# A change to a kernel

A Trainium2 kernel in Tile. Each change is traced through the code before it is run; then its result is given, and at the end why.

## The inputs

From the reference program:

~~~python
D_MODEL = 1024
BATCH = 1
SEQ = 1024
DEPTH = 1
MIX_WIDTH = 512
N_BRANCH = 4
MLA_HEADS = 8
QK_NOPE = 64
QK_ROPE = 32
V_HEAD = 64
Q_LORA = 384
KV_LORA = 256
ROPE_THETA = 10000.0
Q_BLOCK = 128
POOL_WINDOWS = (2, 4, 8, 16)
POOL_GROUP = MIX_WIDTH // 4
SSD_HEADS = 8
SSD_HEADDIM = 64
SSD_GROUPS = 2
SSD_STATE = 64
SSD_CHUNK = 128
CONV_WIDTH = 4
SSD_XBC = SSD_HEADS * SSD_HEADDIM + 2 * SSD_GROUPS * SSD_STATE
LRU_BLOCKS = 8
LRU_BLOCK = MIX_WIDTH // LRU_BLOCKS
LRU_C = 8.0
D_FF = 4 * D_MODEL
PLE_DIM = 256
EPS = 1e-6
SPLIT_SIZES = (Q_LORA, KV_LORA, QK_ROPE,
               MIX_WIDTH,
               MIX_WIDTH, SSD_XBC, SSD_HEADS,
               MIX_WIDTH, MIX_WIDTH,
               N_BRANCH * D_MODEL)
IN_COLS = sum(SPLIT_SIZES)
GRID_W = 64
CTX_LEN = 256
CHUNK = 64
GLA_HEADS = 4
GLA_DK = 64
GLA_DV = 128
GLA_GATE_RANK = 16
GLA_GATE_TAU = 16.0
RET_HEADS = 4
RET_DK = 128
RET_DV = 128
RET_GAMMA_EXP0 = 5
ROPE_BASE = 10000.0
N_EXPERTS = 16
EXPERT_FF = 1408
def setup_inputs(seed=0):
    out = dict(first_inputs(seed))
    for name, value in second_inputs(seed + 1).items():
        if name != "x":
            out[name + "_2"] = value
    return out
def setup_inputs(seed=0):
    import zlib
    import numpy as np
    out = dict(_drawn_inputs(seed))
    spreads = {}
    factors = {'q_norm': 8.0,
     'kv_norm': 8.0,
     'ssd_conv_b': 7.222,
     'lru_conv_b': 3.253,
     'lru_b_a': 64.0,
     'lru_b_i': 64.0,
     'g_ple': 7.845,
     'norm1_w_2': 4.745,
     'gla_gate_b_2': 5.283,
     'gla_norm_w_2': 8.0,
     'ret_norm_w_2': 8.0,
     'norm2_w_2': 6.914}
    for name, (base, spread) in spreads.items():
        noise = np.random.default_rng([zlib.crc32(name.encode()), seed]).standard_normal(out[name].shape)
        drawn = base * np.exp(spread * noise) if base else spread * noise
        out[name] = jnp.asarray(drawn.astype(out[name].dtype))
    for name, factor in factors.items():
        out[name] = (out[name] * factor).astype(out[name].dtype)
    return out
~~~

## The kernel

This version passes the check below. Parts that the changes do not touch are left out, as marked.

~~~python
import math
from contextlib import ExitStack
import numpy as np
import concourse.bass as bass
import concourse.tile as tile
from concourse import mybir
from concourse.bass import ds, ts
from concourse.masks import make_identity
F32 = mybir.dt.float32
F32R = mybir.dt.float32r
BF16 = mybir.dt.bfloat16
I32 = mybir.dt.int32
# ... lines 13 to 21 left out
D = 1024
# ... lines 23 to 27 left out
def emit(tc, I, out, dbg=None):
# ... lines 29 to 32 left out
    const = top.enter_context(tc.tile_pool(name="const", bufs=1))
    dram = top.enter_context(tc.tile_pool(name="dram", bufs=1, space=DRAM))
    bank = {}
    pstack = ExitStack()
    def psum_layout(mm, ax):
        pstack.close()
        bank.update(pool=pstack.enter_context(tc.tile_pool(name="psum", bufs=1, space=PSUM)), mm=mm, ax=ax)
# ... lines 40 to 73 left out
    def split(hi, lo, src, scale=None):
        S.activation(hi, src, AF.Copy, scale=1.0 if scale is None else scale)
        if scale is None:
            V.tensor_sub(lo, src, hi.bitcast(F32))
        else:
            V.scalar_tensor_tensor(lo, src, scale, hi.bitcast(F32), op0=OP.mult, op1=OP.subtract)
# ... lines 80 to 95 left out
    def norm_tile(x, dst, c, row, pool, bufs=2, add=None):
# ... lines 97 to 104 left out
    def bcast_row(pool, src, n, name, bufs=None):
# ... lines 106 to 116 left out
        with tc.tile_pool(name="parp", bufs=1) as pp:
# ... lines 118 to 150 left out
    hh = hs_.enter_context(tc.tile_pool(name="hh", bufs=2))
    wst = ExitStack()
    wp = wst.enter_context(tc.tile_pool(name="wst", bufs=2))
# ... lines 154 to 160 left out
    def fetch_segs(srcs, kt, n):
        hi = wp.tile([128, kt, n], F32R, name="w_hi", tag="wh", bufs=2)
        lo = wp.tile([128, kt, n], F32R, name="w_lo", tag="wl", bufs=2)
        kh = (kt + 1) // 2
        for a in range(0, kt, kh):
# ... lines 166 to 171 left out
            split(hi[:, a:b], lo[:, a:b], r[:, :b - a])
        return hi, lo
# ... lines 174 to 194 left out
    with tc.tile_pool(name="xin", bufs=1) as xp:
# ... lines 196 to 204 left out
        with tc.tile_pool(name="lru", bufs=1) as lp:
# ... lines 206 to 252 left out
        with tc.tile_pool(name="pool", bufs=1) as pp:
# ... lines 254 to 287 left out
        with tc.tile_pool(name="krdt", bufs=1) as kp:
# ... lines 289 to 296 left out
        with tc.tile_pool(name="ssd", bufs=1) as sp:
# ... lines 298 to 415 left out
    def mla():
        with tc.tile_pool(name="mla", bufs=1) as mp, ExitStack() as ctx2:
# ... lines 418 to 449 left out
            np_ = nst.enter_context(tc.tile_pool(name="mlan", bufs=1))
# ... lines 451 to 475 left out
            mp2 = ctx2.enter_context(tc.tile_pool(name="mla2", bufs=1))
# ... lines 477 to 481 left out
            for hg in range(4):
# ... lines 483 to 537 left out
                for s, (i, h) in enumerate(steps):
# ... lines 539 to 546 left out
                    for b in range(0, n, 512):
# ... lines 548 to 556 left out
                        pTs.append(pT)
# ... lines 558 to 563 left out
                    if h == 1:
# ... lines 565 to 569 left out
                        if hg == 3 and i == 3:
                            queue.append(merge_ahead0())
# ... lines 572 to 626 left out
    gp = early.enter_context(tc.tile_pool(name="gst", bufs=1))
# ... lines 628 to 659 left out
    queue.append(gates(gp))
    queue.append(merge_ahead())
# ... lines 662 to 665 left out
    ep = early.enter_context(tc.tile_pool(name="early", bufs=1))
# ... lines 667 to 671 left out
    xrp = fst.enter_context(tc.tile_pool(name="xres", bufs=1, side="right"))
    xres = xrp.tile([128, NT, D], F32, name="xres")
    nrm = fst.enter_context(tc.tile_pool(name="nrm", bufs=1, side="right"))
# ... lines 675 to 679 left out
    with tc.tile_pool(name="merge", bufs=1) as mg:
# ... lines 681 to 717 left out
    for n in ("c_2", "c_ctx_2"):
        t = pm_vec(I[n], n)
        S.activation(t, t, AF.Silu)
        cvec.append(t)
    with tc.tile_pool(name="ff", bufs=1) as fp:
        queue.append(ada(fp))
# ... lines 724 to 776 left out
    dump("x2", xres.rearrange("p i d -> p (i d)"))
# ... lines 778 to 790 left out
    with tc.tile_pool(name="ple", bufs=1) as pl:
# ... lines 792 to 866 left out
    wp = wst.enter_context(tc.tile_pool(name="wst2", bufs=1))
# ... lines 868 to 905 left out
    spool = sm.enter_context(tc.tile_pool(name="small2", bufs=1, side="right"))
# ... lines 907 to 929 left out
    def context():
        with tc.tile_pool(name="ctxh", bufs=1) as hp, ExitStack() as inner:
# ... lines 932 to 939 left out
            cp = inner.enter_context(tc.tile_pool(name="ctx", bufs=1))
# ... lines 941 to 1058 left out
        with tc.tile_pool(name="rrope", bufs=1) as ap:
# ... lines 1060 to 1090 left out
        with tc.tile_pool(name="gtmp", bufs=1) as tp:
# ... lines 1092 to 1108 left out
        with tc.tile_pool(name=f"gla{pr}", bufs=1) as g2:
# ... lines 1110 to 1216 left out
    def retention():
        oT = None
        with tc.tile_pool(name="ret", bufs=1) as rp:
# ... lines 1220 to 1280 left out
            def scores(h, x):
                qT, kT, rv = x
                scs = []
                for g in range(2):
# ... lines 1285 to 1291 left out
                    scs.append(sc)
# ... lines 1293 to 1339 left out
    with tc.tile_pool(name="gla", bufs=1) as gp:
# ... lines 1341 to 1386 left out
        pjp = pj.enter_context(tc.tile_pool(name="proj", bufs=1, side="right"))
# ... lines 1388 to 1390 left out
        queue.append(projections(pjp, cosT, sinT))
# ... lines 1392 to 1403 left out
    rt = fin.enter_context(tc.tile_pool(name="route", bufs=1, side="right"))
# ... lines 1405 to 1408 left out
    rq = rst_.enter_context(tc.tile_pool(name="topk", bufs=1, side="right"))
    x1st = ExitStack()
    rp = x1st.enter_context(tc.tile_pool(name="rout", bufs=1, side="right"))
# ... lines 1412 to 1430 left out
    slot = rt.tile([128, 128], BF16, name="t_io")
    G.iota(slot, pattern=[[1, 128]], base=1, channel_multiplier=0, allow_small_or_imprecise_dtypes=True)
# ... lines 1433 to 1442 left out
    with tc.tile_pool(name="wrt", bufs=1) as tp:
# ... lines 1444 to 1484 left out
    for h in range(2):
        x1 = [rp.tile([128, D], F32, name="x1", bufs=5) for _ in range(4)]
        ss = rp.tile([128, 4, 4], F32, name="q_ss", bufs=2)
        for i in range(4):
            SP.dma_start(x1[i], xfd[h * 512 + i * 128:h * 512 + (i + 1) * 128, :])
        rs = rp.tile([128, 4], F32, name="q_rs", bufs=2)
        def rstd(i):
            r = rs[:, i:i + 1]
            V.tensor_reduce(r, ss[:, i], axis=AX.X, op=OP.add)
            rstd_of(r, r, D)
        wait = []
        for c in range(4):
            w = ahead.pop(0) if ahead else wo(c)
            def part(p, i, k0, k1):
                mm3(p, oT[h], w, k1 - k0, lambda t, k: t[:, k0 + k, i * 128:(i + 1) * 128],
                    lambda t, k: t[:, k0 + k, :], start=k0 == 0, stop=k1 == KD)
            ps = [ps_mm()[:, :256] for _ in range(4)] if h == 0 and c == 0 else None
            if ps:
                for i in range(4):
                    part(ps[i], i, 0, KD - 1)
            for i in range(4):
                if ps:
                    p = ps[i]
                    part(p, i, KD - 1, KD)
                else:
                    p = ps_mm()[:, :256]
                    part(p, i, 0, KD)
                t = rp.tile([128, 256], F32, name="o_t", bufs=3)
                V.tensor_mul(t, p, m2[:, c * 256:(c + 1) * 256])
                xr = x1[i][:, c * 256:(c + 1) * 256]
                (V if c == 3 and h else G).tensor_add(xr, xr, t)
                S.activation(t, xr, AF.Square, accum_out=ss[:, i, c:c + 1])
                wait.append(route(h, i, c, xr))
                if len(wait) > 3:
                    next(wait.pop(0))
                if len(wait) > 2:
                    next(wait[0])
                if c == 3:
                    rstd(i)
                    if h == 0 or i < 3:
                        finish(x1[i], rs[:, i:i + 1], h * 4 + i)
        for _ in range(2):
            for q in wait:
                next(q, None)
        if h == 0:
            mod_row(rp, 0, 5, "m5", dst=m5)
        amod, bmod = rt.tile([128, KD], F32, name="t_am"), rt.tile([128, KD], F32, name="t_bm")
        am = rt.tile([128, 3, KD], F32, name="t_mm")
        for t, src, r in ((am[:, 0], I["b_ada_2"], 4), (amod, modd, 4), (am[:, 1], I["norm2_w_2"], 0),
                          (am[:, 2], I["b_ada_2"], 3), (bmod, modd, 3)):
            SP.dma_start(t, raw(src, r * D, [[KD, 128], [1, KD]]))
        V.tensor_add(amod, amod, am[:, 0])
        V.scalar_tensor_tensor(amod, amod, 1.0, am[:, 1], op0=OP.add, op1=OP.mult)
        V.tensor_add(bmod, bmod, am[:, 2])
        l = lg[:, h * 4:h * 4 + 4]
        V.tensor_mul(l, l, rs[:, :, None].to_broadcast([128, 4, 16]))
        V.tensor_add(l, l, lb[:, None, :].to_broadcast([128, 4, 16]))
    af = rq.tile([128, NT, 16], F32, name="q_af")
    sm_ = rq.tile([128, NT], F32, name="q_sm")
    B = lambda t: t[:, :, None].to_broadcast([128, NT, 16])
    V.tensor_reduce(sm_, lg, axis=AX.X, op=OP.max)
    V.tensor_sub(af, lg, B(sm_))
    S.activation(af, af, AF.Exp)
    V.tensor_reduce(sm_, af, axis=AX.X, op=OP.add)
    V.reciprocal(sm_, sm_)
    V.tensor_mul(af, af, B(sm_))
    afr = rq.tile([128, NT, 16, 8], F32, name="q_afr")
    V.tensor_copy(afr, af[:, :, :, None].to_broadcast([128, NT, 16, 8]))
    aR = rq.tile([128, T], F32, name="q_aR")
    for h in range(2):
        p = ps_ax("q_at")
        for i in range(4):
            P.transpose(p[:, i * 128:(i + 1) * 128], afr[:, h * 4 + i].rearrange("p a b -> p (a b)"), ident)
        if h:
            V.tensor_copy(aR[:, H5(h)], p)
        else:
            S.activation(aR[:, H5(h)], p, AF.Copy)
    finish(x1[3], rs[:, 3:4], 7)
    x1st.close()
    wst.close()
    hs_.close()
    psum_layout(6, 2)
# ... lines 1567 to 1587 stand in the diff
        P.matmul(ps, x[0][:, k], w[0][:, c0:c1], start=k == 0, stop=False)
        P.matmul(ps, x[0][:, k], w[1][:, c0:c1], start=False, stop=False)
        P.matmul(ps, x[1][:, k], w[0][:, c0:c1], start=False, stop=k == last)
    tau = rq.tile([128, 1], I32, name="q_tau")
    G.memset(tau, 0)
    junk = rq.tile([128, T], F32, name="q_junk")
    thr = jk[:, 0:1]
    for d in range(10):
        cnt = rq.tile([128, 1], F32, name="q_cnt", bufs=2)
        dg = rq.tile([128, 1], I32, name="q_dg", bufs=2)
        V.tensor_scalar(junk, aR, thr.bitcast(F32), None, op0=OP.is_ge, op1=OP.add, accum_out=cnt)
        if d < 9:
            tj = rq.tile([128, 1], I32, name="q_tj", bufs=2)
            V.tensor_tensor(tj, tau, jk[:, d + 1:d + 2], op=OP.bitwise_or)
        V.tensor_scalar(cnt, cnt, 127.5, None, op0=OP.is_ge)
        p = ps_ax("q_dgp")
        P.matmul(p[:, 0:1], bo.rearrange("p a b -> p (a b)"), cnt, start=True, stop=True)
        V.tensor_scalar(dg, p[:, 0:1], 1.0, float(1 << (27 - 3 * d)), op0=OP.subtract, op1=OP.mult)
        if d < 9:
            thr = rq.tile([128, 1], I32, name="q_thr", bufs=2)
            V.tensor_tensor(thr, tj, dg, op=OP.bitwise_or)
        V.tensor_tensor(tau, tau, dg, op=OP.bitwise_or)
    p = ps_ax("q_tr")
    P.transpose(p[:, 0:128], tau.bitcast(F32).to_broadcast([128, 128]), ident)
    tb = p[:, 0:128:8][:, :, None].to_broadcast([128, 16, NT])
    m = rq.tile([128, 2, 16, NT], BF16, name="q_m")
    av = af.rearrange("p i e -> p e i")
    V.tensor_tensor(m[:, 0], av, tb, op=OP.is_gt)
    V.tensor_tensor(m[:, 1], av, tb, op=OP.is_equal)
    run = rq.tile([128, 2, 16, NT], BF16, name="q_run")
    flat = lambda t: t.rearrange("p e i -> p (e i)")
    for x in range(2):
        V.tensor_tensor_scan(flat(run[:, x]), flat(reset), flat(m[:, x]), 0.0, op0=OP.mult, op1=OP.add)
    all_ = rq.tile([128, 16, NT], BF16, name="q_all")
    V.tensor_copy(all_, run[:, 0, :, NT - 1:NT].to_broadcast([128, 16, NT]))
    p = ps_ax("q_rk")
    p4 = p[:, 0:256].rearrange("p (x e i) -> p x e i", x=2, e=16)
    for x in range(2):
        o = p[:, x * 128:(x + 1) * 128]
        P.matmul(o, onesb, flat(run[:, x]), start=True, stop=False)
        P.matmul(o, tri1, flat(m[:, x]), start=False, stop=x == 0)
        if x:
            P.matmul(o, onesb, flat(all_), start=False, stop=True)
    u = rq.tile([128, 2, 16, NT], F32, name="q_u")
    V.tensor_mul(u, m, p4)
    V.tensor_add(pos, u[:, 0], u[:, 1])
    a3 = rq.tile([128, 2, NT, 16], F32, name="q_a3")
    V.tensor_copy(vals[:, :, :, 2], af)
    V.tensor_sub(a3[:, 0], af, vals[:, :, :, 2])
    V.tensor_copy(vals[:, :, :, 3], a3[:, 0])
    V.tensor_sub(a3[:, 1], a3[:, 0], vals[:, :, :, 3])
    V.tensor_copy(vals[:, :, :, 4], a3[:, 1])
    def hot(e):
        ohs = []
        for b in range(0, NT, 4):
            oh = mq.tile([128, 4, 128], BF16, name="t_oh", bufs=2)
            V.tensor_tensor(oh, slot[:, None, :].to_broadcast([128, 4, 128]),
                            pos[:, e, b:b + 4, None].to_broadcast([128, 4, 128]), op=OP.is_equal)
            ohs.append(oh)
        return ohs
    def choose(e, ohs):
        p = ps_ax("q_ch")
        for i in range(NT):
            P.matmul(p[:, 0:5], ohs[i // 4][:, i % 4], vals[:, i, e], start=i == 0, stop=i == NT - 1)
        V.tensor_scalar(idx[:, e:e + 1], p[:, 0:1], p[:, 1:2], None, op0=OP.add)
        V.tensor_reduce(gat[:, e:e + 1], p[:, 2:5], axis=AX.X, op=OP.add)
    rst_.close()
    mq = moe.enter_context(tc.tile_pool(name="moe2", bufs=1))
    def gather(e):
        xe = mq.tile([128, D], F32, name="e_x", bufs=1)
        G.indirect_dma_start(out=xe, out_offset=None, in_=h2d,
                             in_offset=bass.IndirectOffsetOnAxis(ap=idx[:, e:e + 1], axis=0))
        return xe
    def turn_x(xe):
        x = (mq.tile([128, KD, 128], F32R, name="e_xh", bufs=2), mq.tile([128, KD, 128], F32R, name="e_xl", bufs=2))
        for b in range(2):
            p = ps_ax("e_xt")
            for j in range(4):
                P.transpose(p[:, j * 128:(j + 1) * 128], xe[:, b * 4 + j::8], ident)
            f = lambda t: t[:, b * 4:b * 4 + 4].rearrange("p j t -> p (j t)")
            t = mq.tile([128, 4, 128], F32, name="e_t", bufs=1)
            V.tensor_mul(t, p.rearrange("p (j t) -> p j t", j=4),
                         amod[:, b * 4:b * 4 + 4, None].to_broadcast([128, 4, 128]))
            G.tensor_add(t, t, bmod[:, b * 4:b * 4 + 4, None].to_broadcast([128, 4, 128]))
            split(f(x[0]), f(x[1]), t.rearrange("p j t -> p (j t)"))
        return x
    def wide(e, which, x, act):
        acc = [ps_mm() for _ in CH]
        src = (I["w_exp_gate_2"], I["w_exp_up_2"])[which][0, e].rearrange("(p j) n -> p (j n)", j=KD)
        for a, n, w in pieces(src, KD * 1408, 1408):
            for (c0, c1), p in zip(CH, acc):
                mmk(p[:, :c1 - c0], x, a // 1408, w, c0, c1, KD - 1)
        for (c0, c1), p in zip(CH, acc):
            if which == 0:
                S.activation(act[:, c0:c1], p[:, :c1 - c0], AF.Silu)
            else:
                V.tensor_mul(act[:, c0:c1], act[:, c0:c1], p[:, :c1 - c0])
    def turn_act(act):
        aT = (mq.tile([128, FFT, 128], F32R, name="e_ah", bufs=1), mq.tile([128, FFT, 128], F32R, name="e_al", bufs=1))
        for b in range(0, FFT, 4):
            n = min(4, FFT - b)
            p = ps_ax("e_at")
            for j in range(n):
                P.transpose(p[:, j * 128:(j + 1) * 128], act[:, b + j::FFT], ident)
            f = lambda t: t[:, b:b + n].rearrange("p j t -> p (j t)")
            split(f(aT[0]), f(aT[1]), p[:, :n * 128])
        return aT
    def down(e, aT):
        acc = [ps_mm() for _ in range(2)]
        src = I["w_exp_down_2"][0, e].rearrange("(p j) n -> p (j n)", j=FFT)
        for a, n, w in pieces(src, FFT * D, 1536):
            for c in range(0, n, 512):
                k, half_ = divmod((a + c) // 512, 2)
                mmk(acc[half_], aT, k, w, c, c + 512, FFT - 1)
        ye = mq.tile([128, D], F32, name="e_y", bufs=1)
        for c, p in enumerate(acc):
            V.scalar_tensor_tensor(ye[:, H5(c)], p, gat[:, e:e + 1], m5[:, H5(c)], op0=OP.mult, op1=OP.mult)
        if e == 15:
            return ye
        G.indirect_dma_start(out=xacc, out_offset=bass.IndirectOffsetOnAxis(ap=idx[:, e:e + 1], axis=0),
                             in_=ye, in_offset=None, compute_op=OP.add)
    def slots_tokens(e):
        o = mq.tile([128, KD, 128], F32R, name="e_ot", tag="e_xh", bufs=2)
        for b in range(0, NT, 4):
            oh = mq.tile([128, 4, 128], F32, name="e_oh", tag="e_t", bufs=1)
            V.tensor_tensor(oh, slot[:, None, :].to_broadcast([128, 4, 128]),
                            pos[:, e, b:b + 4, None].to_broadcast([128, 4, 128]), op=OP.is_equal)
            p = ps_ax("e_op")
            for j in range(4):
                P.transpose(p[:, j * 128:(j + 1) * 128], oh[:, j], ident)
            S.activation(o[:, b:b + 4].rearrange("p j t -> p (j t)"), p, AF.Copy)
        return o
# ... lines 1720 to 1726 stand in the diff
        yh = mq.tile([128, D], F32R, name="y_hi", tag="e_xl", bufs=2)
        yl = mq.tile([128, 1408], F32R, name="y_lo", tag="e_ah", bufs=1)[:, :D]
        for c in range(2):
            split(yh[:, H5(c)], yl[:, H5(c)], ye[:, H5(c)])
        jk = mq.tile([128, 1408], F32, name="z_j", tag="e_act", bufs=1)[:, :D]
        for i in range(NT):
            for c in range(2):
                p = ps_mm()
                P.matmul(p, o[:, i], yh[:, H5(c)], start=True, stop=False)
                P.matmul(p, o[:, i], yl[:, H5(c)], start=False, stop=True)
                V.tensor_add(x2[i][:, H5(c)], x2[i][:, H5(c)], p)
            ssq = mq.tile([128, 1], F32, name="z_ssq", bufs=8)
            S.activation(jk, x2[i], AF.Square, accum_out=ssq)
            rstd_of(ssq, ssq, D)
            if i in (1, 3, 5):
                S.activation(x2[i], x2[i], AF.Copy, scale=ssq)
                G.tensor_mul(x2[i], x2[i], fw)
            else:
                V.scalar_tensor_tensor(x2[i], x2[i], ssq, fw, op0=OP.mult, op1=OP.mult)
            SP.dma_start(out[0, i * 128:(i + 1) * 128, :], x2[i])
    def new_act():
        return mq.tile([128, 1408], F32, name="e_act", bufs=1)
    choose(0, hot(0))
    xs = {0: gather(0)}
    choose(1, hot(1))
    xs[1] = gather(1)
    x, act = turn_x(xs[0]), new_act()
    wide(0, 0, x, act)
    choose(2, hot(2))
    nx = turn_x(xs[1])
    wide(0, 1, x, act)
    for e in range(16):
        if e < 14:
            xs[e + 2] = gather(e + 2)
        aT = turn_act(act)
        if e < 13:
            oh = hot(e + 3)
        if e < 15:
            x, act = nx, new_act()
            wide(e + 1, 0, x, act)
        if e < 13:
            choose(e + 3, oh)
        if e < 14:
            nx = turn_x(xs[e + 2])
        if e == 15:
            o = slots_tokens(15)
        ye = down(e, aT)
        if e < 15:
            wide(e + 1, 1, x, act)
    last(ye, o)
    moe.close()
    fin.close()
    pstack.close()
    top.close()
_INS = ['x', 'p', 'positions', 'g_mix', 'w_in', 'q_norm', 'w_uq', 'kv_norm', 'w_ukv', 'w_pool', 'pool_scale',
        'ssd_conv_w', 'ssd_conv_b', 'ssd_dt_bias', 'ssd_a_log', 'ssd_d', 'ssd_norm', 'lru_conv_w', 'lru_conv_b',
        'lru_w_a', 'lru_b_a', 'lru_w_i', 'lru_b_i', 'lru_lambda', 'w_branch', 'w_out', 'g_mlp', 'w_ff1', 'w_ff2',
        'g_ple', 'w_ple_gate', 'w_ple', 'g_final', 'c_2', 'ctx_2', 'c_ctx_2', 'w_ada_2', 'b_ada_2', 'norm1_w_2',
        'w_in_2', 'gla_gate_w_2', 'gla_gate_b_2', 'ret_decay_logit_2', 'gla_norm_w_2', 'ret_norm_w_2', 'w_out_2',
        'norm2_w_2', 'w_router_2', 'w_exp_gate_2', 'w_exp_up_2', 'w_exp_down_2', 'final_norm_w_2']
def kernel(**inputs):
    import concourse.bacc as bacc
    from concourse.bass_utils import run_bass_kernel_spmd
    nc = bacc.Bacc("TRN2", target_bir_lowering=False, num_devices=1)
    arrays, aps = {}, {}
    for name in _INS:
        a = np.ascontiguousarray(inputs[name])
        arrays[f"in_{name}_dram"] = a
        aps[name] = nc.dram_tensor(f"in_{name}_dram", a.shape, mybir.dt.from_np(a.dtype), kind="ExternalInput").ap()
    out = nc.dram_tensor("out_0_dram", (1, T, D), F32, kind="ExternalOutput").ap()
    with tile.TileContext(nc) as tc:
        emit(tc, aps, out)
    r = run_bass_kernel_spmd(nc, [arrays], core_ids=[0])
    return r.results[0]["out_0_dram"]
~~~

## The check

Each version is built for the chip and then run in the instruction-level simulator with its race detector on. The run must end, and the outputs must be finite and agree with the reference within bounds. A version can fail by a data race, a semaphore race, a deadlock, NaN or inf, wrong values, a read of memory that it has not written, or a refusal by the build. The simulator fills memory that was never written with NaN and refuses most reads of bytes that still belong to an earlier tile. Tile gives a tile its slot at its first write; tiles of one tag take their slots in the order in which the code first writes them, while other ready work may be reordered; a deadlock over slots is found when the kernel is built.

## Change 1, to the kernel above

~~~diff
--- before.py
+++ after.py
@@ -1567,21 +1567,20 @@
     moe = ExitStack()
     mraw = moe.enter_context(tc.tile_pool(name="moe_r", bufs=1))
     mhi = moe.enter_context(tc.tile_pool(name="moe_h", bufs=1))
-    mlo = [moe.enter_context(tc.tile_pool(name=f"moe_l{i}", bufs=1)) for i in range(2)]
     CH = ((0, 512), (512, 1024), (1024, 1408))
     FFT = 11
     count = [0]
-    LO_A = 5
+    RAW, HI = 19, 6
     def pieces(src, width, step):
         for a in range(0, width, step):
             n = min(step, width - a)
-            r = mraw.tile([128, 1536], F32, name="e_raw", bufs=9)
-            hi = mhi.tile([128, 1536], F32R, name="e_hi", bufs=8)
-            q = count[0] % 8 < LO_A
-            lo = mlo[0 if q else 1].tile([128, 1536], F32R, name="e_lo", bufs=LO_A if q else 8 - LO_A)
+            q = f"e_raw{count[0] % RAW}"
+            r = mraw.tile([128, 1536], F32, name="e_raw", tag=q, bufs=1)
+            hi = mhi.tile([128, 1536], F32R, name="e_hi", bufs=HI)
             SP.dma_start(r[:, :n], src[:, a:a + n])
             S.activation(hi[:, :n], r[:, :n], AF.Copy)
             count[0] += 1
+            lo = mraw.tile([128, 1536], F32R, name="e_lo", tag=f"e_raw{(count[0] - 2) % RAW}", bufs=1)
             (G if count[0] <= 8 or count[0] % 7 == 0 else V).tensor_sub(lo[:, :n], r[:, :n], hi[:, :n].bitcast(F32))
             yield a, n, (hi, lo)
     def mmk(ps, x, k, w, c0, c1, last):
@@ -1720,7 +1719,7 @@
     def last(ye, o):
         x2 = []
         for i in range(NT):
-            x2.append(mraw.tile([128, 1536], F32, name="x2", tag="e_raw", bufs=9)[:, :D])
+            x2.append(mraw.tile([128, 1536], F32, name="x2", tag=f"e_raw{(count[0] + i) % RAW}", bufs=1)[:, :D])
             SP.dma_start(x2[i], xacc[i * 128:(i + 1) * 128, :])
         fw = mq.tile([128, D], F32, name="fw", tag="e_x", bufs=1)
         SP.dma_start(fw, raw(I["final_norm_w_2"], 0, [[0, 128], [1, D]]))
~~~

### Trace

1. The diff, hunk by hunk.
- Hunk 1a removes the pools `moe_l0` and `moe_l1` (5 + 3 slots of `e_lo`) and `LO_A`; it adds `RAW, HI = 19, 6`.
- Hunk 1b: `r` moves from tag `e_raw` with 9 slots to 19 one-slot tags `e_raw0` to `e_raw18` in `mraw`; `e_hi` goes from 8 slots to 6.
- Hunk 1c: `lo` (F32R) is allocated in `mraw`, after `count[0] += 1`, under tag `e_raw{(count[0] - 2) % RAW}`.
- Hunk 2: `x2[i]` takes tag `e_raw{(count[0] + i) % RAW}`, one slot each.
No PSUM tile, shape or instruction is added or removed.

2. Tag indices. For piece c, `r` takes tag c % 19. After the increment `count[0]` is c + 1, so `lo` takes tag (c − 1) % 19.
- c = 0: r in 0, lo in (−1) % 19 = 18, still unused.
- c = 1: r in 1, lo in 0, after r0, whose readers are `S.activation(hi…)` and `tensor_sub` of piece 0.
- c = 2: r in 2, lo in 1.
- c = 18: r in 18, after lo0; lo in 17.
- c = 19: r in 0, after lo1; lo in 18, after r18.
- c = 200: r in 10, lo in 9.
Does `lo` ever land on the tag of its own input? That needs c − 1 ≡ c mod 19, which never holds, so `tensor_sub(lo, r, hi)` does not wait for the release of a tile it reads.

3. Write order per tag. Tag t holds r_t, lo_{t+1}, r_{t+19}, lo_{t+20} and so on. The code writes them in that order, and first writes of one tag follow code order. A later `r` cannot take the slot ahead of the `lo` meant for it.

4. Can the slot waits form a cycle?
- lo_c waits for r_{c−1} to be released: the copy and subtraction of piece c − 1.
- r_c waits for lo_{c−18}: the `mmk` matmuls of piece c − 18.
- hi_c waits for hi_{c−6}: the subtraction and matmuls of piece c − 6.
In `wide` and `down` each loop runs `mmk` on the yielded `w` before the generator is resumed: `for a, n, w in pieces(...)`, then `mmk(...)`. Every reader of a tile therefore stands in the code before the next writer of its slot. All waits point backward in program order, and the program order is itself a valid schedule. No code holds more than one piece at a time, so six `e_hi` slots suffice.

5. Neighbours on each engine. On SP the load of r_c now stalls on PE work 18 pieces back. Later SP instructions are other loads, the `x2` and `fw` loads and the output stores; the matmuls of piece c − 18 need none of them. On VectorE and GpSimd, the subtraction of piece c gains a wait on piece c − 1. With `count[0] % 7 == 0` (c = 13) the subtraction runs on G, its predecessor on V and its successor on V. Tile draws the release edge from all accessors of the tile, whichever engine runs them. The ScalarE copy for hi_c waits on matmuls of piece c − 6, which need `x` or `aT`; these come from `split` calls earlier in the code than piece c − 6.

6. The early start. The first loads depend on no compute, only on the space of `mraw`, as before. `mraw` is larger, so it covers more bytes of the pools closed at `wst.close()`, `hs_.close()`. The pool is opened after those closes, as the removed `moe_l` pools were, and slots are given at the first write after release. The waits that leave with the removed pools include the 8-deep `e_lo` rotation; step 4 lists what replaces that rotation.

7. Who writes the bytes read? `mmk` reads `w[1][:, c0:c1]`. In `wide`, n = 1408 and c1 ≤ 1408; `lo[:, :n]` was written by the subtraction under the new tile. In `down`, the width is 11 × 1024 = 11264 = 7 × 1536 + 512; the last piece has n = 512 and `range(0, n, 512)` reads only columns 0 to 511. The stale r bytes above column n are never read through `lo`.

8. Space. A tile is 1536 × 4 = 6144 bytes per partition for F32 and F32R alike. Before: 9 + 8 + 5 + 3 = 25 slots, 153600 bytes. After: 19 + 6 = 25 slots, 153600 bytes. The total is unchanged; the bytes now lie in two pools instead of four. `mraw` needs 116736 bytes in one piece. The four old pools were opened one after the other on the default side, while the live `route` and `topk` pools are on `side="right"`. Some of the remaining allocations are in left-out lines, so the full total cannot be formed.

9. Is an F32R tile legal under a tag that also holds F32 tiles filled by DMA? The operands of each instruction are the same as before: the DMA goes F32 to F32 (`r`), with no cast on SP, and `lo` is written as F32R by V or G in SBUF. The Trainium skill, page "DMA: Bandwidth & Descriptors", states that a float32r destination always counts as a cast and needs GpSimd; here no DMA has an F32R destination, since `r` and `x2` are declared F32. The dtype belongs to the tile, and the tag is sized to its largest tile. The printed code has the same mix in `y_lo`/`e_ah` only with equal dtypes, so it proves nothing here. The Trainium skill does not say whether the builder checks dtypes across tiles of a tag, so this point stays open as a small risk.

10. Hunk 2. Pieces per expert: 8 (gate, 11264 / 1408) + 8 (up) + 8 (down) = 24; 16 experts give `count[0]` = 384 at `last`. 384 = 20 × 19 + 4, so `x2[0..7]` take tags 4 to 11 for NT = 8: eight distinct slots, all live together without conflict. The last pieces: r383 in tag 3, lo383 in tag 2. Tag 4 last held lo366 (365 % 19 = 4); tag 11 last held lo373 (372 % 19 = 11). Their readers are matmuls of `wide(15, 1, …)` and earlier, before `down(15)` in the code. The loads into `x2` wait for those releases.

11. The source `xacc`. The `x2` loads may now be free somewhat earlier than with the 9-slot ring. They read `xacc`, last written by the accumulating scatter in `down(14)`. The Trainium skill, same page, states that a DMA reading what another DMA wrote needs the completion semaphore; slot reuse never gave that order, as the scatter touches no `e_raw` tile. The order is the read-after-write edge Tile tracks on `xacc`. Its declaration is left out, and the diff does not alter either access. `x2[i]` is written over `[:, :D]` by the DMA before `V.tensor_add` reads it.

12. Weighing. No cycle, no unwritten read, the same space and the same arithmetic were found. The riskiest new access is the write of `lo` into the slot of the previous `r`; the offset in `(count[0] - 2) % RAW` after `count[0] += 1` closes it, with Tile's release of r_{c−1}. The residual risks are a build refusal over mixed dtypes in a tag and a slot deadlock, neither shown by the printed lines. The forecast is a pass.

Verdict before the run: it passes the check (chance of passing: 80 in 100).

### Result

The version passed the check.

## Why change 1 passed

A near version deadlocked:

~~~text
DeadlockException: Deadlock detected!
Tile e_lo_24344 (needed by I-24345, InstTensorTensor from kernel.py::1584) is waiting for a slot of tag 'e_raw0' of pool 'moe_r' (bufs=1); all of that tag's slots are held by e_raw_24340.
Tile e_lo_24359 (needed by I-24360, InstTensorTensor from kernel.py::1584) is waiting for a slot of tag 'e_raw1' of pool 'moe_r' (bufs=1); all of that tag's slots are held by e_raw_24355.
Tile e_lo_24374 (needed by I-24375, InstTensorTensor from kernel.py::1584) is waiting for a slot of tag 'e_raw2' of pool 'moe_r' (bufs=1); all of that tag's slots are held by e_raw_24370.
[cut]
~~~

From that version to this one:

~~~diff
--- before.py
+++ after.py
@@ -1581,5 +1581,5 @@
             S.activation(hi[:, :n], r[:, :n], AF.Copy)
             count[0] += 1
-            lo = mraw.tile([128, 1536], F32R, name="e_lo", tag=q, bufs=1)
+            lo = mraw.tile([128, 1536], F32R, name="e_lo", tag=f"e_raw{(count[0] - 2) % RAW}", bufs=1)
             (G if count[0] <= 8 or count[0] % 7 == 0 else V).tensor_sub(lo[:, :n], r[:, :n], hi[:, :n].bitcast(F32))
             yield a, n, (hi, lo)
~~~

The place most easily broken is the tag of `lo` in `pieces`. Every `e_raw` tag now has `bufs=1`, and `tensor_sub(lo[:, :n], r[:, :n], ...)` reads `r` while it writes `lo`. The deciding rule is Tile's slot rule: a tile gets its slot at its first write, as stated with the check, and Tile frees a slot only after all accessors of its holder. An instruction therefore cannot make the first write of another tile of the one-slot tag that holds its own input.

The line `tag=f"e_raw{(count[0] - 2) % RAW}"`, placed after `count[0] += 1`, gives piece c the tag (c − 1) % 19, while `r` has c % 19. The slot taken is that of the previous `r`, whose two readers stand earlier in the code; piece 0 takes the unused `e_raw18`.

The near version wrote `tag=q`. Its message shows `e_lo_24344`, needed by `I-24345`, an `InstTensorTensor`, waiting for `e_raw0`, held by `e_raw_24340`. With `tag=q` the holder is the `r` that this subtraction reads, so the release waits on the instruction that waits for the slot. `e_raw1` and `e_raw2` repeat it.

In `last`, `count[0]` is 16 × 24 = 384, so `x2` takes the eight distinct tags 4 to 11. The chip was not run.

The trace in hindsight. The forecast was right. Step 2 decided it: c − 1 and c never meet modulo 19; step 4 closed the longer cycles. Step 9 rightly found no precedent for mixed dtypes: the shared tags `e_ah`, `e_xh` and `e_xl` hold only F32R tiles in the printed code. The counts 384, tags 4 to 11, lo366, lo373 and 153600 bytes recompute. Step 8 rested on left-out allocations, step 11 on the left-out `xacc` declaration, step 10 on an unprinted NT = 8. The result settles that the build accepts F32 and F32R under one tag, that the pools fit, and that no slot deadlock arises.

To carry over. When an output tile is moved into a ring of one-slot tags shared with its inputs, compute both tag indices at the point of each `tile()` call, after any counter increment, and check that no instruction makes the first write of another tile in the tag that holds a tile it reads.
